# Expert rounds of the MoE stage: semaphore waits thinned on the gather, scatter, matmul, activation and vector streams, with the first round unrolled

A Trainium2 kernel in raw Bass, reviewed for correctness before it was run.

## The reference

~~~python
import jax
import jax.numpy as jnp
from jax import lax
import numpy as np
D_MODEL = 1024
BATCH = 1
SEQ = 512
DEPTH = 1
MEM_LEN = 256
N_ATT_HEADS = 8
ATT_HEAD_DIM = 64
ATT_WIDTH = N_ATT_HEADS * ATT_HEAD_DIM
N_RWKV_HEADS = 8
RWKV_HEAD_DIM = 64
RWKV_WIDTH = N_RWKV_HEADS * RWKV_HEAD_DIM
MIX_WIDTH = ATT_WIDTH + RWKV_WIDTH
MOBA_BLOCK = 256
MOBA_TOP_BLOCKS = 3
MOBA_Q_CHUNK = 16
DECAY_LORA = 64
ICLR_LORA = 64
VRES_LORA = 32
GATE_LORA = 128
RWKV_GN_EPS = 64e-5
N_MEM_HEADS = 4
MEM_HEAD_DIM = D_MODEL // N_MEM_HEADS
N_EXPERTS = 32
N_EXPERT_GROUPS = 8
EXPERTS_PER_GROUP = N_EXPERTS // N_EXPERT_GROUPS
TOP_K = 2
D_EXPERT = 512
MOE_ROW_BLOCK = 128
LN_EPS = 1e-5
RMS_EPS = 1e-6
NEG_INF = -1e30
DEEPNORM_ALPHA = (2 * DEPTH) ** 0.25
DEEPNORM_BETA = (8 * DEPTH) ** -0.25
SHIFT_COLS = 3 * RWKV_WIDTH + DECAY_LORA + ICLR_LORA + GATE_LORA
IN_COLS = 3 * ATT_WIDTH + SHIFT_COLS
RWKV_SPLITS = (RWKV_WIDTH, 2 * RWKV_WIDTH, 3 * RWKV_WIDTH, 3 * RWKV_WIDTH + DECAY_LORA, 3 * RWKV_WIDTH + DECAY_LORA + ICLR_LORA)
kernel_name = 'hybrid_moba_rwkv7_moe_deepnorm'
def layer_norm(x, g, b):
    xf = x.astype(jnp.float32)
    mu = jnp.mean(xf, -1, keepdims=True)
    var = jnp.mean(jnp.square(xf - mu), -1, keepdims=True)
    return ((xf - mu) * lax.rsqrt(var + LN_EPS) * g + b).astype(x.dtype)
def alibi_slopes(n_heads):
    return 2.0 ** (-8.0 * jnp.arange(1, n_heads + 1, dtype=jnp.float32) / n_heads)
def token_shift(z):
    return jnp.pad(z, ((0, 0), (1, 0), (0, 0)))[:, :-1]
def moba_attention(q, k, v):
    B, S, H, hd = q.shape
    nb = -(-S // MOBA_BLOCK)
    s_pad = nb * MOBA_BLOCK
    ksel = max(1, min(MOBA_TOP_BLOCKS, nb - 1))
    pad = ((0, 0), (0, 0), (0, s_pad - S), (0, 0))
    qh = jnp.pad(q.transpose(0, 2, 1, 3), pad) * hd ** -0.5
    kh = jnp.pad(k.transpose(0, 2, 1, 3), pad)
    vh = jnp.pad(v.transpose(0, 2, 1, 3), pad)
    kb = kh.reshape(B, H, nb, MOBA_BLOCK, hd)
    vb = vh.reshape(B, H, nb, MOBA_BLOCK, hd)
    kmean = jnp.mean(kb, axis=3)
    slopes = alibi_slopes(H)[None, :, None, None]
    bi = jnp.arange(B)[:, None, None, None]
    hi = jnp.arange(H)[None, :, None, None]
    blk_ids = jnp.arange(nb)
    offs = jnp.arange(MOBA_BLOCK)
    n_sel = ksel * MOBA_BLOCK
    def chunk(start):
        cur = start // MOBA_BLOCK
        pos_q = start + jnp.arange(MOBA_Q_CHUNK)
        qc = lax.dynamic_slice(qh, (0, 0, start, 0), (B, H, MOBA_Q_CHUNK, hd))
        gate = jnp.einsum('bhqd,bhnd->bhqn', qc, kmean)
        gate = jnp.where(blk_ids < cur, gate, NEG_INF)
        _, idx = lax.top_k(gate, ksel)
        valid = jnp.arange(ksel) < cur
        k_sel = kb[bi, hi, idx]
        v_sel = vb[bi, hi, idx]
        s_sel = jnp.einsum('bhqd,bhqnld->bhqnl', qc, k_sel)
        dist_sel = pos_q[:, None, None] - (idx[..., None] * MOBA_BLOCK + offs)
        s_sel = jnp.where(valid[:, None], s_sel - slopes[..., None] * dist_sel, NEG_INF)
        k_own = lax.dynamic_slice(kh, (0, 0, cur * MOBA_BLOCK, 0), (B, H, MOBA_BLOCK, hd))
        v_own = lax.dynamic_slice(vh, (0, 0, cur * MOBA_BLOCK, 0), (B, H, MOBA_BLOCK, hd))
        dist_own = pos_q[:, None] - (cur * MOBA_BLOCK + offs)[None, :]
        s_own = jnp.einsum('bhqd,bhld->bhql', qc, k_own)
        s_own = jnp.where(dist_own >= 0, s_own - slopes * dist_own, NEG_INF)
        logits = jnp.concatenate([s_sel.reshape(B, H, MOBA_Q_CHUNK, n_sel), s_own], axis=-1)
        p = jax.nn.softmax(logits, axis=-1)
        p_sel = p[..., :n_sel].reshape(B, H, MOBA_Q_CHUNK, ksel, MOBA_BLOCK)
        p_own = p[..., n_sel:]
        return (jnp.einsum('bhqnl,bhqnld->bhqd', p_sel, v_sel)
                + jnp.einsum('bhql,bhld->bhqd', p_own, v_own))
    starts = jnp.arange(0, s_pad, MOBA_Q_CHUNK)
    out = lax.map(chunk, starts)
    out = out.transpose(1, 2, 0, 3, 4).reshape(B, H, s_pad, hd)[:, :, :S]
    return out.transpose(0, 2, 1, 3)
def rwkv7_recurrence(r, w, k, v, a, b):
    B, S, H, hd = r.shape
    def step(state, inp):
        r_t, w_t, k_t, v_t, a_t, b_t = inp
        sa = jnp.einsum('bhij,bhj->bhi', state, a_t)
        state = (state * w_t[:, :, None, :] + sa[..., None] * b_t[:, :, None, :]
                 + v_t[..., None] * k_t[:, :, None, :])
        return state, jnp.einsum('bhij,bhj->bhi', state, r_t)
    xs = tuple(t.transpose(1, 0, 2, 3) for t in (r, w, k, v, a, b))
    _, y = lax.scan(step, jnp.zeros((B, H, hd, hd), jnp.float32), xs)
    return y.transpose(1, 0, 2, 3)
def rwkv7_time_mix(r, k, v, zw, za, zg, w0, w_decay_up, a0, w_iclr_up, w_gate_up,
                   k_k, k_a, r_k, lnx_g, lnx_b):
    B, S, _ = r.shape
    H, hd = N_RWKV_HEADS, RWKV_HEAD_DIM
    log_w = -jax.nn.softplus(-(w0 + jnp.tanh(zw) @ w_decay_up)) - 0.5
    decay = jnp.exp(-jnp.exp(log_w))
    a = jax.nn.sigmoid(a0 + za @ w_iclr_up)
    g = jax.nn.sigmoid(zg) @ w_gate_up
    heads = lambda t: t.reshape(B, S, H, hd)
    kk = heads(k * k_k)
    kk = kk * lax.rsqrt(jnp.maximum(jnp.sum(kk * kk, -1, keepdims=True), 1e-24))
    k = heads(k * (1.0 + (a - 1.0) * k_a))
    r, v, a = heads(r), heads(v), heads(a)
    y = rwkv7_recurrence(r, heads(decay), k, v, -kk, kk * a)
    mu = jnp.mean(y, -1, keepdims=True)
    var = jnp.mean(jnp.square(y - mu), -1, keepdims=True)
    y = ((y - mu) * lax.rsqrt(var + RWKV_GN_EPS)).reshape(B, S, RWKV_WIDTH) * lnx_g + lnx_b
    bonus = (jnp.sum(r * k * r_k, -1, keepdims=True) * v).reshape(B, S, RWKV_WIDTH)
    return (y + bonus) * g
def memory_cross_attention(x, mem, w_q, w_kv, w_o):
    B, S, D = x.shape
    q = (x @ w_q).reshape(B, S, N_MEM_HEADS, MEM_HEAD_DIM).astype(jnp.float32)
    kv = (mem @ w_kv).reshape(B, mem.shape[1], 2, N_MEM_HEADS, MEM_HEAD_DIM).astype(jnp.float32)
    s = jnp.einsum('bshd,bmhd->bhsm', q, kv[:, :, 0]) * MEM_HEAD_DIM ** -0.5
    p = jax.nn.softmax(s, axis=-1)
    o = jnp.einsum('bhsm,bmhd->bshd', p, kv[:, :, 1]).reshape(B, S, D).astype(x.dtype)
    return o @ w_o
def route(xf, w_router, b_router):
    s = jax.nn.sigmoid((xf @ w_router).astype(jnp.float32))
    sel = s + b_router.astype(jnp.float32)
    grp = jnp.sum(lax.top_k(sel.reshape(-1, N_EXPERT_GROUPS, EXPERTS_PER_GROUP), 2)[0], -1)
    g_best = jnp.argmax(grp, axis=-1)
    in_grp = (jnp.arange(N_EXPERTS) // EXPERTS_PER_GROUP)[None, :] == g_best[:, None]
    _, e_idx = lax.top_k(jnp.where(in_grp, sel, NEG_INF), TOP_K)
    w = jnp.take_along_axis(s, e_idx, axis=-1)
    return e_idx, w / jnp.sum(w, -1, keepdims=True)
def moe_ffn(xf, e_idx, gate, w_gate, w_up, w_down):
    N, D = xf.shape
    A = N * TOP_K
    eid = e_idx.reshape(-1)
    tok = jnp.repeat(jnp.arange(N), TOP_K)
    gt = gate.reshape(-1)
    order = jnp.argsort(eid)
    eid_s, tok_s, gt_s = eid[order], tok[order], gt[order]
    counts = jnp.bincount(eid, length=N_EXPERTS)
    off = jnp.cumsum(counts) - counts
    pcounts = (counts + MOE_ROW_BLOCK - 1) // MOE_ROW_BLOCK * MOE_ROW_BLOCK
    pend = jnp.cumsum(pcounts)
    poff = pend - pcounts
    dest = poff[eid_s] + (jnp.arange(A) - off[eid_s])
    M = A + N_EXPERTS * MOE_ROW_BLOCK
    n_blk = M // MOE_ROW_BLOCK
    row_tok = jnp.full((M,), N, jnp.int32).at[dest].set(tok_s.astype(jnp.int32))
    row_gate = jnp.zeros((M,), xf.dtype).at[dest].set(gt_s)
    blk_expert = jnp.minimum(jnp.searchsorted(pend, jnp.arange(n_blk) * MOE_ROW_BLOCK, side='right'), N_EXPERTS - 1)
    x_rows = jnp.concatenate([xf, jnp.zeros((1, D), xf.dtype)], 0)[row_tok]
    x_rows = x_rows.reshape(n_blk, MOE_ROW_BLOCK, D)
    def expert_block(args):
        xb, e = args
        h = jax.nn.silu(xb @ w_gate[e]) * (xb @ w_up[e])
        return h @ w_down[e]
    y = lax.map(expert_block, (x_rows, blk_expert)).reshape(M, D)
    return jax.ops.segment_sum(y * row_gate[:, None], row_tok, num_segments=N + 1)[:N]
def setup_inputs(seed: int = 0) -> dict:
    key = jax.random.key(seed)
    ks = iter(jax.random.split(key, 40))
    f32 = jnp.float32
    def nrm(shape, scale):
        return jax.random.normal(next(ks), shape, f32) * scale
    def unif(shape, lo, hi):
        return jax.random.uniform(next(ks), shape, f32, lo, hi)
    beta = DEEPNORM_BETA
    rv = 3 * ATT_WIDTH + 2 * RWKV_WIDTH
    col_scale = (jnp.ones((IN_COLS,), f32).at[2 * ATT_WIDTH:3 * ATT_WIDTH].set(beta)
                 .at[rv:rv + RWKV_WIDTH].set(beta))
    kv_scale = jnp.concatenate([jnp.ones((D_MODEL,), f32), jnp.full((D_MODEL,), beta, f32)])
    dm1 = max(DEPTH - 1, 0)
    return {
        'x': nrm((BATCH, SEQ, D_MODEL), 1.0),
        'mem': nrm((BATCH, MEM_LEN, D_MODEL), 1.0),
        'w_in': nrm((DEPTH, D_MODEL, IN_COLS), D_MODEL ** -0.5) * col_scale,
        'w_in_vres': nrm((dm1, D_MODEL, VRES_LORA), D_MODEL ** -0.5),
        'mu_shift': unif((DEPTH, SHIFT_COLS), 0.0, 1.0),
        'mu_vres': unif((dm1, VRES_LORA), 0.0, 1.0),
        'w0': unif((DEPTH, RWKV_WIDTH), -3.0, 0.0),
        'w_decay_up': nrm((DEPTH, DECAY_LORA, RWKV_WIDTH), 0.5 * DECAY_LORA ** -0.5),
        'a0': nrm((DEPTH, RWKV_WIDTH), 0.1),
        'w_iclr_up': nrm((DEPTH, ICLR_LORA, RWKV_WIDTH), ICLR_LORA ** -0.5),
        'v0': nrm((dm1, RWKV_WIDTH), 0.1),
        'w_vres_up': nrm((dm1, VRES_LORA, RWKV_WIDTH), VRES_LORA ** -0.5),
        'w_gate_up': nrm((DEPTH, GATE_LORA, RWKV_WIDTH), GATE_LORA ** -0.5),
        'k_k': 0.85 + nrm((DEPTH, RWKV_WIDTH), 0.05),
        'k_a': 1.0 + nrm((DEPTH, RWKV_WIDTH), 0.05),
        'r_k': nrm((DEPTH, N_RWKV_HEADS, RWKV_HEAD_DIM), 0.1),
        'lnx_g': 1.0 + nrm((DEPTH, RWKV_WIDTH), 0.05),
        'lnx_b': nrm((DEPTH, RWKV_WIDTH), 0.02),
        'attn_out_g': 1.0 + nrm((DEPTH, ATT_WIDTH), 0.05),
        'w_out': nrm((DEPTH, MIX_WIDTH, D_MODEL), beta * MIX_WIDTH ** -0.5),
        'w_mem_q': nrm((DEPTH, D_MODEL, D_MODEL), D_MODEL ** -0.5),
        'w_mem_kv': nrm((DEPTH, D_MODEL, 2 * D_MODEL), D_MODEL ** -0.5) * kv_scale,
        'w_mem_o': nrm((DEPTH, D_MODEL, D_MODEL), beta * D_MODEL ** -0.5),
        'w_router': nrm((D_MODEL, N_EXPERTS), D_MODEL ** -0.5),
        'b_router': nrm((N_EXPERTS,), 0.01),
        'w_exp_gate': nrm((DEPTH, N_EXPERTS, D_MODEL, D_EXPERT), D_MODEL ** -0.5),
        'w_exp_up': nrm((DEPTH, N_EXPERTS, D_MODEL, D_EXPERT), D_MODEL ** -0.5),
        'w_exp_down': nrm((DEPTH, N_EXPERTS, D_EXPERT, D_MODEL), beta * D_EXPERT ** -0.5),
        'ln_g': 1.0 + nrm((DEPTH, 3, D_MODEL), 0.05),
        'ln_b': nrm((DEPTH, 3, D_MODEL), 0.02),
    }
def reference(x, mem, w_in, w_in_vres, mu_shift, mu_vres, w0, w_decay_up, a0, w_iclr_up,
              v0, w_vres_up, w_gate_up, k_k, k_a, r_k, lnx_g, lnx_b, attn_out_g, w_out,
              w_mem_q, w_mem_kv, w_mem_o, w_router, b_router, w_exp_gate, w_exp_up,
              w_exp_down, ln_g, ln_b):
    B, S, D = x.shape
    f32 = jnp.float32
    v_first = None
    for l in range(DEPTH):
        w_comb = w_in[l] if l == 0 else jnp.concatenate([w_in[l], w_in_vres[l - 1]], axis=1)
        z = x @ w_comb
        att = z[..., :3 * ATT_WIDTH].astype(f32).reshape(B, S, 3, N_ATT_HEADS, ATT_HEAD_DIM)
        o_att = moba_attention(att[:, :, 0], att[:, :, 1], att[:, :, 2])
        o_att = (o_att * lax.rsqrt(jnp.mean(o_att * o_att, -1, keepdims=True) + RMS_EPS)
                 * attn_out_g[l].reshape(N_ATT_HEADS, ATT_HEAD_DIM)).reshape(B, S, ATT_WIDTH)
        zs = z[..., 3 * ATT_WIDTH:3 * ATT_WIDTH + SHIFT_COLS].astype(f32)
        zs = zs + (token_shift(zs) - zs) * mu_shift[l]
        r, kr, vr, zw, za, zg = jnp.split(zs, RWKV_SPLITS, axis=-1)
        if l == 0:
            v_first = vr
        else:
            zv = z[..., 3 * ATT_WIDTH + SHIFT_COLS:].astype(f32)
            zv = zv + (token_shift(zv) - zv) * mu_vres[l - 1]
            vr = vr + (v_first - vr) * jax.nn.sigmoid(v0[l - 1] + zv @ w_vres_up[l - 1])
        o_rwkv = rwkv7_time_mix(r, kr, vr, zw, za, zg, w0[l], w_decay_up[l], a0[l], w_iclr_up[l],
                                w_gate_up[l], k_k[l], k_a[l], r_k[l], lnx_g[l], lnx_b[l])
        mix = jnp.concatenate([o_att, o_rwkv], axis=-1).astype(x.dtype)
        x = layer_norm(DEEPNORM_ALPHA * x + mix @ w_out[l], ln_g[l, 0], ln_b[l, 0])
        x = layer_norm(DEEPNORM_ALPHA * x + memory_cross_attention(x, mem, w_mem_q[l], w_mem_kv[l], w_mem_o[l]),
                       ln_g[l, 1], ln_b[l, 1])
        xf = x.reshape(B * S, D)
        e_idx, gate = route(xf, w_router, b_router)
        y = moe_ffn(xf, e_idx, gate.astype(x.dtype), w_exp_gate[l], w_exp_up[l], w_exp_down[l])
        x = layer_norm(DEEPNORM_ALPHA * x + y.reshape(B, S, D), ln_g[l, 2], ln_b[l, 2])
    return x
_drawn_inputs = setup_inputs
def setup_inputs(seed=0):
    import zlib
    import numpy as np
    out = dict(_drawn_inputs(seed))
    spreads = {}
    factors = {'lnx_b': 3.293, 'a0': 3.931, 'k_k': 2.723, 'lnx_g': 2.779}
    for name, (base, spread) in spreads.items():
        noise = np.random.default_rng([zlib.crc32(name.encode()), seed]).standard_normal(out[name].shape)
        drawn = base * np.exp(spread * noise) if base else spread * noise
        out[name] = jnp.asarray(drawn.astype(out[name].dtype))
    for name, factor in factors.items():
        out[name] = (out[name] * factor).astype(out[name].dtype)
    return out
~~~

## The kernel before

This version passed the check below.

Parts that the change does not touch are left out, as marked.

~~~python
from contextlib import ExitStack
import concourse.bass as bass
from concourse import mybir
ALU = mybir.AluOpType
ACT = mybir.ActivationFunctionType
F32 = mybir.dt.float32
I32 = mybir.dt.int32
U32 = mybir.dt.uint32
AX_X = mybir.AxisListType.X
P = 128
S = 512
D = 1024
KT = D // P
NT = S // P
MEM = 256
MT = MEM // P
H = 8
HD = 64
W = H * HD
NJ = W // P
CH = 64
NC = S // CH
MH = 4
MHD = D // MH
NE = 32
NGRP = 8
EPG = NE // NGRP
DE = 512
FT = DE // P
CAP = 64
TOP_K = 2
OFF = 1 << 20
NEG = -1e30
LN_EPS = 1e-5
RMS_EPS = 1e-6
GN_EPS = 64e-5
ALPHA = 2.0 ** 0.25
DECAY = 0.6065306597126334
ATT0 = 3 * W
SLOT = KT * 512
ROWS = {}
# ... lines 42 to 46 left out
NROWS = _n
def hybrid_decoder_trunk(nc, x, mem, w_in, mu_shift, w0, w_decay_up, a0, w_iclr_up, w_gate_up, k_k, k_a,
# ... lines 49 to 51 left out
    with ctx:
        def sb(name, shape, dt=F32):
            return ctx.enter_context(nc.sbuf_tensor(name, shape, dt))
        def sem(name):
            return ctx.enter_context(nc.semaphore(name))
        part_sems = []
        def part_sem(name):
            part_sems.append(nc.alloc_semaphore(name=name))
# ... lines 60 to 68 left out
        bank = [ctx.enter_context(nc.psum_tensor(f"bank{i}", [P, 512], F32)) for i in range(8)]
# ... lines 70 to 84 left out
        def finish_early(t):
            out_done = sem("out_done")
            with nc.Block() as block:
                @block.sync
                def _(sp):
# ... lines 90 to 100 left out
        GL, GK, GR, GV, GAV, GAQ, GAK, GKV, GO, GQ, GMO = 0, 1, 2, 3, 4, 5, 6, 7, 11, 13, 15
# ... lines 102 to 109 left out
        A = ExitStack()
        with A:
            def sa(name, shape, dt=F32):
                return A.enter_context(nc.sbuf_tensor(name, shape, dt))
# ... lines 114 to 124 left out
            with A1:
                def s1(name, shape, dt=F32):
                    return A1.enter_context(nc.sbuf_tensor(name, shape, dt))
# ... lines 128 to 161 left out
                def wait_bank_free(eng, n):
                    if n >= 8:
# ... lines 164 to 166 left out
                        else:
                            eng.wait_ge({"dec": dec_read, "icl": icl_read, "nrm": nrm_read}[kind], j + 1)
                with nc.Block() as block:
                    @block.sync
                    def _(sp):
# ... lines 172 to 208 left out
                    def _(pe):
# ... lines 210 to 225 left out
                        for n, (kind, j) in enumerate(jobs):
# ... lines 227 to 236 left out
                            elif kind == "dec":
                                pe.wait_ge(up_here, 48)
                                pe.wait_ge(tanh_done, 1)
                                nc.tensor.matmul(dst[:, :], wup[0:64, j * P:(j + 1) * P], lf[0:64, :],
                                                 start=True, stop=True).then_inc(job_full, 1)
                            elif kind == "icl":
                                pe.wait_ge(shifted, 1)
                                nc.tensor.matmul(dst[:, :], wup[64:128, j * P:(j + 1) * P], lf[64:128, :],
                                                 start=True, stop=True).then_inc(job_full, 1)
                            else:
                                pe.wait_ge(sq_done, j + 1)
                                nc.tensor.matmul(dst[:, :], blkones[:, :], sq[:, j, :],
                                                 start=True, stop=True).then_inc(job_full, 1)
                    @block.scalar
                    def _(act):
# ... lines 252 to 376 left out
            with A2:
                def s2(name, shape, dt=F32):
                    return A2.enter_context(nc.sbuf_tensor(name, shape, dt))
                NG = (NC // 2) * 2
# ... lines 381 to 404 left out
                with nc.Block() as block:
# ... lines 406 to 413 left out
                    def _(pe):
# ... lines 415 to 431 left out
                        for n in range(NG):
# ... lines 433 to 447 left out
                            for p in range(2):
                                for cp in range(2):
                                    c = 2 * cpair + cp
                                    cs = slice(c * CH, (c + 1) * CH)
                                    for i, left in enumerate((bt, kt_)):
                                        for hp in range(2):
                                            j = 2 * quad + p
                                            o = (2 * p + i) * 2 * CH
                                            ins = nc.tensor.matmul(bank[hp][half[cp], o:o + 2 * CH],
                                                                   left[half[hp], j, cs], ar[half[hp], :, j, cs],
                                                                   start=True, stop=True)
                                            if (p, cp, i) == (1, 1, 1):
                                                ins.then_inc(g_full, 1)
                            if n:
                                pe.wait_ge(y_done, 2 * n)
                            for p in range(2):
                                for cp in range(2):
                                    c = 2 * cpair + cp
                                    cs = slice(c * CH, (c + 1) * CH)
                                    for hp in range(2):
                                        j = 2 * quad + p
                                        ins = nc.tensor.matmul(bank[2 + hp][half[cp], p * CH:(p + 1) * CH],
                                                               ar[half[hp], 0, j, cs], bt[half[hp], j, cs],
                                                               start=True, stop=True)
                                        if (p, cp) == (1, 1):
                                            ins.then_inc(nt_full, 1)
# ... lines 474 to 476 left out
                            for u, (p, hp) in enumerate(units):
                                for cp in range(2):
                                    ins = nc.tensor.matmul(bank[4 + cp][half[cp], u * CH:(u + 1) * CH],
                                                           gg[half[cp], b, hp, p, 1, 0, :],
                                                           tm[half[cp], b, p, 2, hp * CH:(hp + 1) * CH],
                                                           start=True, stop=True)
                                    if u == 3:
                                        ins.then_inc(akv_full, 1)
                            pe.wait_ge(nt_masked, 2 * n + 2)
                            for m in range(6):
# ... lines 487 to 493 left out
                                if m < 5:
                                    for u in range(4):
                                        for which in ((0, 1) if m < 4 else (0,)):
                                            for cp in range(2):
                                                o = (2 * u + which) * CH
                                                ins = nc.tensor.matmul(bank[cp][half[cp], o:o + CH],
                                                                       power(1 - which, cp, u),
                                                                       power(which, cp, u), start=True, stop=True)
                                                if u == 3 and which == (1 if m < 4 else 0):
                                                    ins.then_inc(sq_full, 1)
# ... lines 504 to 507 left out
                                for u in range(4):
                                    for cp in range(2):
                                        o = 2 * u * CH
                                        ins = nc.tensor.matmul(bank[2 + cp][half[cp], o:o + 2 * CH],
                                                               power(0, cp, u), ux[half[cp], b, u, :, :],
                                                               start=True, stop=True)
                                        if u == 3:
                                            ins.then_inc(ax_full, 1)
                            fill(3 * n + 1)
                            pe.wait_ge(ax_added, 12 * n + 12)
                            for u, (p, hp) in enumerate(units):
                                hs_ = slice(hp * CH, (hp + 1) * CH)
                                for kind in range(4):
                                    for cp in range(2):
                                        r, o = half[cp], (4 * p + kind) * CH
                                        dst = bank[cp][half[hp], o:o + CH]
                                        M, U = ux[r, b, u, 0, :], ux[r, b, u, 1, :]
# ... lines 525 to 532 left out
                            for cp in range(2):
# ... lines 534 to 539 left out
                                for p in range(2):
                                    for hp in range(2):
                                        j = 2 * quad + p
                                        s_in = st[half[hp], j, c % 2, :]
                                        nc.tensor.matmul(bank[base + hp][half[hp], p * CH:(p + 1) * CH],
                                                         ft[half[hp], cp, p, :], s_in, start=True, stop=True)
                                for p in range(2):
                                    for hp in range(2):
                                        j = 2 * quad + p
                                        s_in = st[half[hp], j, c % 2, :]
                                        ins = nc.tensor.matmul(bank[base + hp][half[hp], (2 + p) * CH:(3 + p) * CH],
                                                               s_in, rr[half[hp], cp, p, :], start=True, stop=True)
                                ins.then_inc(sy_full, 1)
                    @block.scalar
# ... lines 554 to 650 left out
            with A3:
                def s3(name, shape, dt=F32):
                    return A3.enter_context(nc.sbuf_tensor(name, shape, dt))
# ... lines 654 to 678 left out
                NOUT = NJ
                qunits = [(h, q) for h in range(H) for q in range(NT)]
                LAG = 2
# ... lines 682 to 686 left out
                def mfill_after(h):
                    return [NOUT + h // 2] if h % 2 == 1 else []
                with nc.Block() as block:
                    @block.sync
                    def _(sp):
# ... lines 692 to 697 left out
                    def _(pool):
                        link(pool, pool.iota(dist[:, :], pattern=[[1, 512]], base=-384, channel_multiplier=-1,
                                             allow_small_or_imprecise_dtypes=True))
                        pool.affine_select(out=dist[:, :], in_=dist[:, :], compare_op=ALU.is_ge, fill=NEG,
                                           base=384, pattern=[[-1, 512]], channel_multiplier=1)\
                            .then_inc(dist_done, 1)
                    @block.tensor
                    def _(pe):
# ... lines 706 to 726 left out
                        for j in range(NJ):
                            nc.tensor.matmul(bank[j][:, :], blkones[:, :], bt[:, j, :], start=True, stop=True)\
                                .then_inc(mu_full, 1)
                        pe.wait_ge(mem_here, 16)
# ... lines 731 to 739 left out
                        for j in range(NJ):
                            pe.wait_ge(ysq_done, j + 1)
                            nc.tensor.matmul(bank[j][:, :], blkones[:, :], ysq[:, j % 2, :], start=True, stop=True)\
                                .then_inc(var_full, 1)
                        mfill(1)
                        for j in range(NJ):
                            if j:
                                pe.wait_ge(bon_read, j)
                                pe.wait_ge(gate_read, j)
                            nc.tensor.matmul(bank[4][:, :], blkones[:, :], rf[:, j, :], start=True, stop=True)\
                                .then_inc(bon_full, 1)
                            nc.tensor.matmul(bank[5][:, :], wg[:, j * P:(j + 1) * P], sgz[:, :], start=True, stop=True)\
                                .then_inc(gate_full, 1)
                            if j in (1, 2):
                                mfill(j + 1)
                        def scores(n):
# ... lines 756 to 762 left out
                            nc.tensor.matmul(bank[n % 3][:, 0:nk], qT[r, j, q * P:(q + 1) * P], kT[r, j, 0:nk],
                                             start=True, stop=True).then_inc(s_full, 1)
                        def values(n):
                            h, q = qunits[n]
# ... lines 767 to 992 left out
        B = ExitStack()
        with B:
            def sB(name, shape, dt=F32):
                return B.enter_context(nc.sbuf_tensor(name, shape, dt))
# ... lines 997 to 1001 left out
            qm_full, qm_read = sem("qm_full"), sem("qm_read")
            with nc.Block() as block:
                @block.sync
                def _(sp):
# ... lines 1006 to 1080 left out
            mu_ = [(h, t) for h in range(MH) for t in range(NT)]
            with nc.Block() as block:
                @block.tensor
                def _(pe):
# ... lines 1085 to 1184 left out
            xs_rows = nc.dram_tensor("xs_rows", (S, D), F32, kind="Internal").ap()
            table = nc.dram_tensor("table", (S * NE, 4), I32, kind="Internal").ap()
# ... lines 1187 to 1195 left out
            with nc.Block() as block:
# ... lines 1197 to 1213 left out
                def _(pool):
# ... lines 1215 to 1219 left out
                    link(pool, pool.iota(from_last[:, :], pattern=[[-1, NE]], base=NE, channel_multiplier=0,
                                         allow_small_or_imprecise_dtypes=True))
                    link(pool, pool.iota(eidx[:, :], pattern=[[1, NE]], base=0, channel_multiplier=0,
                                         allow_small_or_imprecise_dtypes=True))
                    link(pool, pool.iota(thresholds[:, :], pattern=[[CAP, S // CAP - 1]], base=CAP,
                                         channel_multiplier=0, allow_small_or_imprecise_dtypes=True))
                    link(pool, pool.memset(ones[:, :], 1.0))
                    link(pool, pool.affine_select(out=before[:, :], in_=ones[:, :], compare_op=ALU.is_gt,
# ... lines 1228 to 1239 left out
                def _(pe):
# ... lines 1241 to 1270 left out
                    pe.wait_ge(oh_done, 1)
                    nc.tensor.matmul(bank[2][:, 0:P], before[:, :], oh[:, 2, :, :], start=True, stop=True)
                    nc.tensor.matmul(bank[2][:, P:2 * P], ones[:, :], oh[:, 2, :, :], start=True, stop=True)\
                        .then_inc(rk_full, 1)
                @block.scalar
# ... lines 1276 to 1287 left out
                def _(dve):
# ... lines 1289 to 1307 left out
                    V = nc.vector
                    link(dve, V.tensor_tensor(sel[:, :, :], aff[:, :, :], brb[:, :].unsqueeze(1)
                                              .to_broadcast([P, NT, NE]), ALU.add))
                    s4 = sel[:, :, :].rearrange("p t (g i) -> p (t g) i", i=EPG)
                    pr6 = pair[:, :, :, :].rearrange("p t g i -> p (t g) i")
                    V.tensor_tensor(pr6[:, :, 0:3], s4[:, :, 0:3], s4[:, :, 1:4], ALU.add)
                    V.tensor_tensor(pr6[:, :, 3:5], s4[:, :, 0:2], s4[:, :, 2:4], ALU.add)
                    link(dve, V.tensor_tensor(pr6[:, :, 5:6], s4[:, :, 0:1], s4[:, :, 3:4], ALU.add))
                    grp, geq, gsel = (g8[:, i, :, :] for i in range(3))
                    link(dve, V.tensor_reduce(grp, pair[:, :, :, :], AX_X, ALU.max))
                    def first_largest(values, n, tmp_, onehot, wts, m):
                        shape = [P, NT, n]
                        link(dve, V.tensor_reduce(m, values, AX_X, ALU.max))
                        link(dve, V.tensor_tensor(tmp_, values, m.unsqueeze(2).to_broadcast(shape), ALU.is_equal))
                        link(dve, V.tensor_tensor(tmp_, tmp_, wts.unsqueeze(1).to_broadcast(shape), ALU.mult))
                        link(dve, V.tensor_reduce(m, tmp_, AX_X, ALU.max))
                        link(dve, V.tensor_tensor(onehot, tmp_, m.unsqueeze(2).to_broadcast(shape), ALU.is_equal))
                    first_largest(grp, NGRP, geq, gsel, from_last[:, NE - NGRP:NE], t1c[:, 0, :])
                    out_, masked, tmp_ = (sc3[:, i, :, :] for i in range(3))
                    gb = gsel.rearrange("p t g -> p (t g)").unsqueeze(2).to_broadcast([P, NT * NGRP, EPG])
                    as4 = lambda v: v.rearrange("p t (g i) -> p (t g) i", i=EPG)
                    link(dve, V.tensor_scalar(as4(out_), gb, 1.0, -NEG, ALU.subtract, ALU.mult))
                    link(dve, V.tensor_tensor(as4(masked), as4(sel[:, :, :]), gb, ALU.mult))
                    link(dve, V.tensor_tensor(masked, masked, out_, ALU.add))
                    first_largest(masked, NE, tmp_, oh[:, 0, :, :], from_last[:, :], t1c[:, 1, :])
                    link(dve, V.scalar_tensor_tensor(masked, oh[:, 0, :, :], 3 * NEG, masked, ALU.mult, ALU.add))
                    first_largest(masked, NE, tmp_, oh[:, 1, :, :], from_last[:, :], t1c[:, 2, :])
                    V.tensor_tensor(oh[:, 2, :, :], oh[:, 0, :, :], oh[:, 1, :, :], ALU.add).then_inc(oh_done, 1)
                    for k in range(TOP_K):
                        link(dve, V.tensor_tensor(tmp_, oh[:, k, :, :], aff[:, :, :], ALU.mult))
                        link(dve, V.tensor_reduce(wsel[:, k, :], tmp_, AX_X, ALU.add))
                    link(dve, V.tensor_tensor(wsel[:, 2, :], wsel[:, 0, :], wsel[:, 1, :], ALU.add))
                    link(dve, V.reciprocal(wsel[:, 2, :], wsel[:, 2, :]))
                    for k in range(TOP_K):
                        V.tensor_tensor(ent[:, :, k, 2].bitcast(F32), wsel[:, k, :], wsel[:, 2, :], ALU.mult)
                    dve.wait_ge(rk_full, 1)
                    cum = bank[2][:, 0:P].rearrange("p (t e) -> p t e", t=NT)
                    tot = bank[2][:, P:2 * P].rearrange("p (t e) -> p t e", t=NT)
                    offs = sc3[:, 0, :, :]
                    link(dve, V.memset(offs[:, 0, :], 0.0))
                    for t in range(1, NT):
                        link(dve, V.tensor_tensor(offs[:, t, :], tot[:, t - 1, :], offs[:, t - 1, :], ALU.add))
                    link(dve, V.tensor_tensor(counts[:, :], tot[:, NT - 1, :], offs[:, NT - 1, :], ALU.add))
                    link(dve, V.tensor_tensor(rank[:, :, :], cum, offs, ALU.add))
                    link(dve, V.tensor_reduce(most_f[:, :], counts[:, :], AX_X, ALU.max))
                    link(dve, V.tensor_scalar(blk_f[:, :], thresholds[:, :], most_f[:, 0:1], None, ALU.is_lt))
                    link(dve, V.tensor_reduce(most_f[:, :], blk_f[:, :], AX_X, ALU.add))
                    link(dve, V.tensor_copy(more_i[:, :], most_f[:, :]))
                    link(dve, V.tensor_scalar(rank[:, :, :], rank[:, :, :], float(NE), None, ALU.mult))
                    link(dve, V.tensor_tensor(rank[:, :, :], rank[:, :, :], eidx[:, :].unsqueeze(1)
                                              .to_broadcast([P, NT, NE]), ALU.add))
                    for k in range(TOP_K):
                        link(dve, V.tensor_tensor(tmp_, oh[:, k, :, :], rank[:, :, :], ALU.mult))
                        link(dve, V.tensor_reduce(dst_f[:, :, k:k + 1], tmp_, AX_X, ALU.add))
                    V.tensor_copy(dst_i[:, :, :], dst_f[:, :, :]).then_inc(ent_done, 1)
            if stop == 5:
                return finish_early(xT[:, 0, :])
        NR = NE // 2
        tabs = sb("tabs", [P, NE, 4], I32)
        halfp = sb("halfp", [P, 3])
        tokc = sb("tokc", [P, 2, 1], I32)
        rowc = sb("rowc", [P, 2, 1], I32)
        gatec = sb("gatec", [P, 2, 1])
        xg = sb("xg", [CAP, 2, D])
        xgT = sb("xgT", [P, 2, KT, CAP])
        sil = sb("sil", [CAP, 2, DE])
        hb = sb("hb", [CAP, 2, DE])
        hT = sb("hT", [P, 2, FT, CAP])
        ye = sb("ye", [P, 2, DE])
        y_rows = nc.dram_tensor("y_rows", (TOP_K * S * 2, D // 2), F32, kind="Internal").ap()
        table_v = table.rearrange("(r e) f -> r e f", e=NE)
        n3 = Norm(2)
        tabs_here, tabs_done, xg_zero = sem("tabs_here"), sem("tabs_done"), sem("xg_zero")
        y_read = [sem(f"y_read{i}") for i in range(NT)]
        out_done = sem("out_done")
        def side_sems(name):
            return [sem(f"{name}{s}") for s in range(2)]
        xg_here, xgt_full, xgt_read = side_sems("xg_here"), side_sems("xgt_full"), side_sems("xgt_read")
        gu_full, sil_done, h_done = side_sems("gu_full"), side_sems("sil_done"), side_sems("h_done")
        ht_full, ht_read, y_full = side_sems("ht_full"), side_sems("ht_read"), side_sems("y_full")
        y_scaled, y_out = side_sems("y_scaled"), side_sems("y_out")
        gate_col, tokc_done, rowc_done = side_sems("gate_col"), side_sems("tokc_done"), side_sems("rowc_done")
        both = (0, 1)
        def further_blocks(eng, body):
            n = eng.value_load(more_i[0:1, 0:1], min_val=0, max_val=S // CAP - 1)
            with eng.If(n > 0):
                with eng.Fori(1, n + 1) as blk:
                    body(blk)
        with nc.Block() as block:
            @block.sync
            def _(sp):
                n3.load(sp)
                def table_in(blk):
                    for h in both:
                        sp.dma_start(tabs[h * CAP:(h + 1) * CAP, :, :], table_v[bass.ds(blk * CAP, CAP), :, :]
                                     ).then_inc(tabs_here, 16)
                def weights(r, i):
                    for s in both:
                        sp.wait_ge(gu_full[s], i)
                        load_expert(sp, 2 * r + s, s, 0)
                        load_expert(sp, 2 * r + s, s, 1)
                        sp.wait_ge(y_full[s], i)
                        load_expert(sp, 2 * r + s, s, 2)
                table_in(0)
                with sp.Fori(1, NR) as r:
                    weights(r, r)
                def block_(blk):
                    for s in both:
                        sp.wait_ge(y_out[s], 16 * NR * blk)
                    table_in(blk)
                    with sp.Fori(0, NR) as r:
                        weights(r, blk * NR + r)
                further_blocks(sp, block_)
            @block.gpsimd
            def _(pool):
                link(pool, pool.memset(halfp[0:CAP, 0:2], 0.0))
                link(pool, pool.memset(halfp[CAP:P, 0:1], 1.0))
                link(pool, pool.memset(halfp[CAP:P, 1:2], 0.0))
                link(pool, pool.memset(halfp[:, 2:3], 1.0))
                pool.memset(xg[:, :, :], 0.0).then_inc(xg_zero, 1)
                zero_i, one_f = halfp[:, 1:2].bitcast(I32), halfp[:, 2:3]
                limit = pool.alloc_register(name="limit")
                limits = pool.alloc_register(name="limits")
                pool.reg_mov(limits, 0)
                def below(rows):
                    pool.reg_add(limit, limits, rows - 1)
                    return limit
                pool.wait_ge(xg_zero, 1)
                def gather(r, i, s):
                    pool.wait_ge(xg_here[s], 16 * i)
                    pool.tensor_tensor(tokc[:, s, :], tabs[:, 2 * r + s, 0:1], zero_i, ALU.add).then_inc(tokc_done[s], 1)
                    pool.wait_ge(tokc_done[s], i + 1)
                    pool.wait_ge(xgt_full[s], i)
                    pool.indirect_dma_start(xg[:, s, :], None, xs_rows[:, :],
                                            bass.IndirectOffsetOnAxis(tokc[0:CAP, s, :].bitcast(U32), 0),
                                            bounds_check=below(S), oob_is_err=False).then_inc(xg_here[s], 16)
                def scatter(r, i, s):
                    pool.wait_ge(y_out[s], 16 * i)
                    pool.wait_ge(y_scaled[s], i)
                    pool.tensor_tensor(rowc[:, s, :], tabs[:, 2 * r + s, 1:2], zero_i, ALU.add).then_inc(rowc_done[s], 1)
                    pool.wait_ge(rowc_done[s], i + 1)
                    pool.tensor_tensor(gatec[:, s, :], tabs[:, 2 * r + s, 2:3].bitcast(F32), one_f, ALU.mult).then_inc(gate_col[s], 1)
                    pool.wait_ge(y_scaled[s], i + 1)
                    pool.indirect_dma_start(y_rows[:, :], bass.IndirectOffsetOnAxis(rowc[:, s, :].bitcast(U32), 0),
                                            ye[:, s, :], None, bounds_check=below(TOP_K * S * 2), oob_is_err=False)\
                        .then_inc(y_out[s], 16)
                def rounds(first):
                    for s in both:
                        gather(0, first, s)
                    with pool.Fori(0, NR - 1) as r:
                        for s in both:
                            gather(r + 1, first + r + 1, s)
                        for s in both:
                            scatter(r, first + r, s)
                    for s in both:
                        scatter(NR - 1, first + NR - 1, s)
                pool.wait_ge(tabs_done, 1)
                rounds(0)
                def block_(blk):
                    pool.wait_ge(xg_zero, 1)
                    pool.wait_ge(tabs_done, blk + 1)
                    rounds(blk * NR)
                further_blocks(pool, block_)
                for s in both:
                    pool.wait_ge(y_out[s], 16 * NR)
            @block.tensor
            def _(pe):
                def turn(dst, src, first):
                    if first:
                        return nc.tensor.matmul(dst, src, ident[0:CAP, 0:CAP], start=True, stop=True)
                    return nc.tensor.transpose(dst, src, ident[0:CAP, 0:CAP])
                def round_(i):
                    for s in both:
                        pe.wait_ge(xg_here[s], 16 * (i + 1))
                        pe.wait_ge(xgt_read[s], i)
                        for k in range(KT):
                            last = turn(bank[s][:, k * CAP:(k + 1) * CAP], xg[:, s, k:D:KT], k == 0)
                        last.then_inc(xgt_full[s], 1)
                    for s in both:
                        pe.wait_ge(xgt_read[s], i + 1)
                        pe.wait_ge(gate_here[s], 16 * (i + 1))
                        pe.wait_ge(up_in[s], 16 * (i + 1))
                        pe.wait_ge(h_done[s], i)
                        for k in range(KT):
                            for m in both:
                                last = nc.tensor.matmul(bank[2 + s][m * CAP:(m + 1) * CAP, :], xgT[:, s, k, :],
                                                        expert_slot(s, m)[:, k * DE:(k + 1) * DE],
                                                        start=(k == 0), stop=(k == KT - 1))
                        last.then_inc(gu_full[s], 1)
                    for s in both:
                        pe.wait_ge(h_done[s], i + 1)
                        pe.wait_ge(ht_read[s], i)
                        for k in range(FT):
                            last = turn(bank[4 + s][:, k * CAP:(k + 1) * CAP], hb[:, s, k:DE:FT], k == 0)
                        last.then_inc(ht_full[s], 1)
                        pe.wait_ge(ht_read[s], i + 1)
                        pe.wait_ge(down_here[s], 16 * (i + 1))
                        pe.wait_ge(y_scaled[s], i)
                        for k in range(FT):
                            for m in both:
                                o = k * D + m * 512
                                last = nc.tensor.matmul(bank[6 + s][m * CAP:(m + 1) * CAP, :], hT[:, s, k, :],
                                                        expert_slot(s, 2)[:, o:o + 512],
                                                        start=(k == 0), stop=(k == FT - 1))
                        last.then_inc(y_full[s], 1)
                with pe.Fori(0, NR) as r:
                    round_(r)
                def block_(blk):
                    with pe.Fori(0, NR) as r:
                        round_(blk * NR + r)
                further_blocks(pe, block_)
            @block.scalar
            def _(act):
                def round_(i):
                    for s in both:
                        act.wait_ge(xgt_full[s], i + 1)
                        nc.scalar.activation(xgT[:, s, :, :].rearrange("p k c -> p (k c)"), bank[s][:, :], ACT.Copy)\
                            .then_inc(xgt_read[s], 1)
                    for s in both:
                        act.wait_ge(gu_full[s], i + 1)
                        act.wait_ge(h_done[s], i)
                        nc.scalar.activation(sil[:, s, :], bank[2 + s][0:CAP, :], ACT.Silu).then_inc(sil_done[s], 1)
                    for s in both:
                        act.wait_ge(y_full[s], i + 1)
                        act.wait_ge(gate_col[s], i + 1)
                        act.wait_ge(y_out[s], 16 * i)
                        nc.scalar.activation(ye[:, s, :], bank[6 + s][:, :], ACT.Copy, scale=gatec[:, s, :])\
                            .then_inc(y_scaled[s], 1)
                with act.Fori(0, NR) as r:
                    round_(r)
                def block_(blk):
                    with act.Fori(0, NR) as r:
                        round_(blk * NR + r)
                further_blocks(act, block_)
            @block.vector
            def _(dve):
                def rows_of(blk):
                    dve.wait_ge(tabs_here, 32 * (blk + 1))
                    nc.vector.tensor_scalar(tabs[:, :, 1], tabs[:, :, 1], 2.0, halfp[:, 0:1], ALU.mult, ALU.add)\
                        .then_inc(tabs_done, 1)
                def round_(i):
                    for s in both:
                        dve.wait_ge(sil_done[s], i + 1)
                        dve.wait_ge(ht_full[s], i)
                        nc.vector.tensor_tensor(hb[:, s, :], bank[2 + s][CAP:P, :], sil[:, s, :], ALU.mult)\
                            .then_inc(h_done[s], 1)
                    for s in both:
                        dve.wait_ge(ht_full[s], i + 1)
                        dve.wait_ge(y_full[s], i)
                        nc.vector.tensor_copy(hT[:, s, :, :].rearrange("p k c -> p (k c)"),
                                              bank[4 + s][:, 0:FT * CAP]).then_inc(ht_read[s], 1)
                dve.wait_ge(xg_zero, 1)
                rows_of(0)
                with dve.Fori(0, NR) as r:
                    round_(r)
                def block_(blk):
                    rows_of(blk)
                    with dve.Fori(0, NR) as r:
                        round_(blk * NR + r)
                further_blocks(dve, block_)
        yb = ring[:, 0:NT * 2 * D].rearrange("p (t k d) -> p t k d", t=NT, k=TOP_K)
        y_v = y_rows.rearrange("(k t h) c -> t k (h c)", k=TOP_K, h=2)
        with nc.Block() as block:
            @block.sync
            def _(sp):
                for t in range(NT):
                    sp.dma_start(yb[:, t, :, :], y_v[t * P:(t + 1) * P, :, :]).then_inc(y_read[t], 16)
                for t in range(NT):
                    sp.wait_ge(n3.shifted, t + 1)
                    sp.dma_start(out[0, t * P:(t + 1) * P, :], x1[:, t, :]).then_inc(out_done, 16)
                sp.wait_ge(out_done, 16 * NT)
            @block.scalar
            def _(act):
                for t in range(NT):
                    n3.root(act, t)
            @block.vector
            def _(dve):
                for t in range(NT):
                    dve.wait_ge(y_read[t], 16)
                    link(dve, nc.vector.tensor_tensor(yb[:, t, 0, :], yb[:, t, 0, :], yb[:, t, 1, :], ALU.add))
                    for hf in range(2):
                        v = slice(hf * 512, (hf + 1) * 512)
                        nc.vector.scalar_tensor_tensor(x1[:, t, v], x1[:, t, v], ALPHA, yb[:, t, 0, v],
                                                       ALU.mult, ALU.add).then_inc(n3.added, 1)
                    n3.statistics(dve, t)
                    if t:
                        n3.scale(dve, t - 1)
                n3.scale(dve, NT - 1)
_INS = ["x", "mem", "w_in", "mu_shift", "w0", "w_decay_up", "a0", "w_iclr_up", "w_gate_up", "k_k", "k_a", "r_k",
        "lnx_g", "lnx_b", "attn_out_g", "w_out", "w_mem_q", "w_mem_kv", "w_mem_o", "w_router", "b_router",
        "w_exp_gate", "w_exp_up", "w_exp_down", "ln_g", "ln_b"]
def kernel(**inputs):
    import numpy as np
    import concourse.bacc as bacc
    from concourse.bass_utils import run_bass_kernel_spmd
    nc = bacc.Bacc("TRN2", target_bir_lowering=False, num_devices=1)
    arrays, args = {}, []
    for name in _INS:
        a = np.ascontiguousarray(inputs[name])
        arrays[f"in_{name}"] = a
        args.append(nc.dram_tensor(f"in_{name}", a.shape, mybir.dt.from_np(a.dtype), kind="ExternalInput").ap())
    out = nc.dram_tensor("out_0", (1, S, D), F32, kind="ExternalOutput").ap()
    hybrid_decoder_trunk(nc, *args, out)
    result = run_bass_kernel_spmd(nc, [arrays], core_ids=[0])
    return result.results[0]["out_0"]
~~~

## The change

The change cuts the number of semaphore waits that Pool, PE, ACT and DVE execute in every expert round. A wait goes when the engine has already waited for the same event, or when another wait it keeps implies that event through a chain of engines. The first round is taken out of the loops on the Pool and tensor streams, so that its waits for a count of zero disappear. The work, its order and all increments are meant to stay the same.

~~~diff
--- before.py
+++ after.py
@@ -1432,38 +1432,42 @@
                 def below(rows):
                     pool.reg_add(limit, limits, rows - 1)
                     return limit
                 pool.wait_ge(xg_zero, 1)
-                def gather(r, i, s):
-                    pool.wait_ge(xg_here[s], 16 * i)
+                def gather(r, i, s, start=False):
+                    if not start:
+                        pool.wait_ge(xgt_full[s], i)
                     pool.tensor_tensor(tokc[:, s, :], tabs[:, 2 * r + s, 0:1], zero_i, ALU.add).then_inc(tokc_done[s], 1)
                     pool.wait_ge(tokc_done[s], i + 1)
-                    pool.wait_ge(xgt_full[s], i)
                     pool.indirect_dma_start(xg[:, s, :], None, xs_rows[:, :],
                                             bass.IndirectOffsetOnAxis(tokc[0:CAP, s, :].bitcast(U32), 0),
                                             bounds_check=below(S), oob_is_err=False).then_inc(xg_here[s], 16)
-                def scatter(r, i, s):
-                    pool.wait_ge(y_out[s], 16 * i)
-                    pool.wait_ge(y_scaled[s], i)
+                def scatter(r, i, s, start=False):
+                    if not start:
+                        pool.wait_ge(y_out[s], 16 * i)
                     pool.tensor_tensor(rowc[:, s, :], tabs[:, 2 * r + s, 1:2], zero_i, ALU.add).then_inc(rowc_done[s], 1)
                     pool.wait_ge(rowc_done[s], i + 1)
                     pool.tensor_tensor(gatec[:, s, :], tabs[:, 2 * r + s, 2:3].bitcast(F32), one_f, ALU.mult).then_inc(gate_col[s], 1)
                     pool.wait_ge(y_scaled[s], i + 1)
                     pool.indirect_dma_start(y_rows[:, :], bass.IndirectOffsetOnAxis(rowc[:, s, :].bitcast(U32), 0),
                                             ye[:, s, :], None, bounds_check=below(TOP_K * S * 2), oob_is_err=False)\
                         .then_inc(y_out[s], 16)
-                def rounds(first):
+                def rounds(first, start=False):
                     for s in both:
-                        gather(0, first, s)
-                    with pool.Fori(0, NR - 1) as r:
+                        gather(0, first, s, start)
+                    for s in both:
+                        gather(1, first + 1, s)
+                    for s in both:
+                        scatter(0, first, s, start)
+                    with pool.Fori(1, NR - 1) as r:
                         for s in both:
                             gather(r + 1, first + r + 1, s)
                         for s in both:
                             scatter(r, first + r, s)
                     for s in both:
                         scatter(NR - 1, first + NR - 1, s)
                 pool.wait_ge(tabs_done, 1)
-                rounds(0)
+                rounds(0, start=True)
                 def block_(blk):
                     pool.wait_ge(xg_zero, 1)
                     pool.wait_ge(tabs_done, blk + 1)
                     rounds(blk * NR)
@@ -1475,43 +1479,42 @@
                 def turn(dst, src, first):
                     if first:
                         return nc.tensor.matmul(dst, src, ident[0:CAP, 0:CAP], start=True, stop=True)
                     return nc.tensor.transpose(dst, src, ident[0:CAP, 0:CAP])
-                def round_(i):
+                def round_(i, start=False):
                     for s in both:
                         pe.wait_ge(xg_here[s], 16 * (i + 1))
-                        pe.wait_ge(xgt_read[s], i)
                         for k in range(KT):
                             last = turn(bank[s][:, k * CAP:(k + 1) * CAP], xg[:, s, k:D:KT], k == 0)
                         last.then_inc(xgt_full[s], 1)
                     for s in both:
                         pe.wait_ge(xgt_read[s], i + 1)
                         pe.wait_ge(gate_here[s], 16 * (i + 1))
                         pe.wait_ge(up_in[s], 16 * (i + 1))
-                        pe.wait_ge(h_done[s], i)
                         for k in range(KT):
                             for m in both:
                                 last = nc.tensor.matmul(bank[2 + s][m * CAP:(m + 1) * CAP, :], xgT[:, s, k, :],
                                                         expert_slot(s, m)[:, k * DE:(k + 1) * DE],
                                                         start=(k == 0), stop=(k == KT - 1))
                         last.then_inc(gu_full[s], 1)
                     for s in both:
                         pe.wait_ge(h_done[s], i + 1)
-                        pe.wait_ge(ht_read[s], i)
                         for k in range(FT):
                             last = turn(bank[4 + s][:, k * CAP:(k + 1) * CAP], hb[:, s, k:DE:FT], k == 0)
                         last.then_inc(ht_full[s], 1)
                         pe.wait_ge(ht_read[s], i + 1)
                         pe.wait_ge(down_here[s], 16 * (i + 1))
-                        pe.wait_ge(y_scaled[s], i)
+                        if not start:
+                            pe.wait_ge(y_scaled[s], i)
                         for k in range(FT):
                             for m in both:
                                 o = k * D + m * 512
                                 last = nc.tensor.matmul(bank[6 + s][m * CAP:(m + 1) * CAP, :], hT[:, s, k, :],
                                                         expert_slot(s, 2)[:, o:o + 512],
                                                         start=(k == 0), stop=(k == FT - 1))
                         last.then_inc(y_full[s], 1)
-                with pe.Fori(0, NR) as r:
+                round_(0, start=True)
+                with pe.Fori(1, NR) as r:
                     round_(r)
                 def block_(blk):
                     with pe.Fori(0, NR) as r:
                         round_(blk * NR + r)
@@ -1524,14 +1527,12 @@
                         nc.scalar.activation(xgT[:, s, :, :].rearrange("p k c -> p (k c)"), bank[s][:, :], ACT.Copy)\
                             .then_inc(xgt_read[s], 1)
                     for s in both:
                         act.wait_ge(gu_full[s], i + 1)
-                        act.wait_ge(h_done[s], i)
                         nc.scalar.activation(sil[:, s, :], bank[2 + s][0:CAP, :], ACT.Silu).then_inc(sil_done[s], 1)
                     for s in both:
                         act.wait_ge(y_full[s], i + 1)
                         act.wait_ge(gate_col[s], i + 1)
-                        act.wait_ge(y_out[s], 16 * i)
                         nc.scalar.activation(ye[:, s, :], bank[6 + s][:, :], ACT.Copy, scale=gatec[:, s, :])\
                             .then_inc(y_scaled[s], 1)
                 with act.Fori(0, NR) as r:
                     round_(r)
@@ -1547,14 +1548,12 @@
                         .then_inc(tabs_done, 1)
                 def round_(i):
                     for s in both:
                         dve.wait_ge(sil_done[s], i + 1)
-                        dve.wait_ge(ht_full[s], i)
                         nc.vector.tensor_tensor(hb[:, s, :], bank[2 + s][CAP:P, :], sil[:, s, :], ALU.mult)\
                             .then_inc(h_done[s], 1)
                     for s in both:
                         dve.wait_ge(ht_full[s], i + 1)
-                        dve.wait_ge(y_full[s], i)
                         nc.vector.tensor_copy(hT[:, s, :, :].rearrange("p k c -> p (k c)"),
                                               bank[4 + s][:, 0:FT * CAP]).then_inc(ht_read[s], 1)
                 dve.wait_ge(xg_zero, 1)
                 rows_of(0)
~~~

## The check

The check is the build for the chip, then a run in the instruction-level simulator with its race detector on. The run must end, and the outputs must be finite and agree with the reference within bounds. The ways it can end:

A. it passes
B. a data race: two accesses to the same memory (SBUF, PSUM or DRAM) that nothing orders, a PSUM bank conflict among them
C. a semaphore race: a wait that different increments can meet, or an increment or clear that is not ordered with a wait and can change what the wait sees
D. deadlock or hang: instructions wait on each other for ever, whether the build finds the cycle, the simulator stops, or the run times out
E. NaN or inf turns up in an output or on the way
F. wrong values: finite, but they differ from the reference by more than the check allows
G. a read of memory that was never written or still holds another tile's data, or an access out of bounds
H. the build refuses the kernel: no space, an operand or instruction that the hardware rules do not allow, or a check of the builder such as low-precision accumulation
I. the chip stops the program with an error

## The review, before the run

The arithmetic and operands are untouched. The questions are whether each dropped wait is still implied, whether any semaphore's next increment can overtake a wait, and whether the unrolled loops cover the same trips. Below, round i is the round in hand, and every chain holds per side s.

**Trips.** Pool formerly ran gather 0, then for r = 0..14 gather r+1 and scatter r, then scatter 15. It now runs gather 0, gather 1, scatter 0, then `pool.Fori(1, NR - 1)` for r = 1..14, then scatter 15. The sequence is the same. PE runs `round_(0, start=True)` and then 1..15. Further blocks call `rounds(blk * NR)` and `round_(blk * NR + r)` without `start`, so they keep the real waits.

**tokc and xg (gather).** `pool.wait_ge(xg_here[s], 16 * i)` is gone. Pool now waits `xgt_full[s] >= i` before it rewrites `tokc`. PE raises that count to i only after `pe.wait_ge(xg_here[s], 16 * i)` in round i-1. Gather i-1 has therefore landed and finished with `tokc`, and the transposes have read `xg`. Two gathers never share `xg_here` in flight.

**rowc, gatec, ye (scatter).** Pool keeps `y_out[s] >= 16 * i`, which protects `rowc`. The dropped `y_scaled >= i` was already waited for by Pool before it issued scatter i-1, so `gatec` is free. ACT lost `y_out >= 16 * i` before it writes `ye`, but keeps `gate_col[s] >= i + 1`. Pool raises that count only after its own `y_out` wait. In round 0 there is no earlier scatter.

**bank[s], bank[2+s], bank[4+s] (PE).** In round i-1 PE already waited `xgt_read >= i`, `h_done >= i` and `ht_read >= i`, each later in that round than the write it guards. The dropped waits repeated them. `h_done` also covers the ACT read of bank[2+s], since DVE waits `sil_done` first. bank[6+s] keeps `y_scaled[s] >= i`; only the zero case is skipped.

**sil.** ACT lost `h_done >= i`. It waits `gu_full >= i + 1`; those matmuls follow PE's round i-1 wait for `h_done >= i`.

**hb.** DVE lost `ht_full >= i`, but waited for exactly that before its round i-1 copy to `hT`.

**hT, least trusted.** DVE lost `y_full >= i`, which said that the down matmuls of round i-1 had read `hT`. What remains is `ht_full >= i + 1`, raised by round i transposes. These come after the down matmuls in PE program order. The Trainium skill's "TensorE: Matmul & The Clock Gate" says matmuls start and end in program order. The passing version already relies on this: one `last.then_inc(gu_full[s], 1)` stands for sixteen matmuls. The chain holds.

**Will the race detector accept chains?** The passing version already needed them. SP reloads gate slots after `gu_full` without waiting on the load's own semaphore. DVE reads bank[2+s] knowing only `sil_done`. ACT overwrites `xgT` on the strength of its previous round's `gu_full` wait.

**Semaphore overtaking, numbers for round i.**
- `xgt_full` reaches i+2 only after gather i+1, which follows Pool's wait for i+1.
- `gu_full` reaches i+2 only after PE saw `h_done` i+1 (so ACT passed its wait) and after the reload of the gate slot (so SP passed its wait).
- `sil_done` and `h_done` reach i+2 only through `gu_full` i+2, after the older waits.
- `y_full` reaches i+2 only after `y_scaled` i+1 and the next down weights.
- `gate_col` reaches i+2 only after `y_out` reaches 16(i+1), and that scatter follows ACT's `y_scaled`.

**Deadlock.** Gather i waited on `xgt_full` before its DMA in any case; only the small `tokc` write moved behind it. Scatter r-1 still precedes gather r+1, so ACT gets its gate column and no new cycle appears.

**Build and memory.** Indices stay in range: `2 * (r + 1) + s` is at most 31. No allocations or dtypes change, no register-valued operand is of a new kind, and no read loses its writer.

Chances: A 92%, B 3%, C 2%, D 1%, E 0.3%, F 0.5%, G 0.2%, H 0.7%, I 0.3%.

Forecast: A

## The result

The version passed the check.

## Which parts matter

Each of these was run through the same check:

- the change without its part at lines 1499 to 1505 (from `pe.wait_ge(ht_read[s], i)`) of the kernel before: passed the check

## Why

The change removes waits, moves one (`xgt_full` on Pool) and unrolls the first round on Pool and PE, so it holds if every removed wait is implied by one that stays and the trips are the same. The claims below are read from the code except where a run is named.

**Offsets of the gather.** The removed wait is `pool.wait_ge(xg_here[s], 16 * i)`. Pool now waits `pool.wait_ge(xgt_full[s], i)` before it rewrites `tokc`. PE makes the i-th increment of `xgt_full` at the end of the transposes of round i-1, after `pe.wait_ge(xg_here[s], 16 * (i + 1))` with i-1 in place of i, which is 16·i. So gather i-1 has landed before its offsets are overwritten.

The move matters as much as the removal. In the old code the `xgt_full` wait stood after the `tokc` write. Had it stayed there with `xg_here` gone, gather i could have overwritten `tokc` while gather i-1 was still reading it. Inside a block, the scatter between them, where there is one, waits only for rounds before i-1. That variant was not run.

**`ye` and the scatter.** ACT lost `act.wait_ge(y_out[s], 16 * i)`. It keeps `act.wait_ge(gate_col[s], i + 1)`, and from round 1 on Pool increments `gate_col` only after its own `pool.wait_ge(y_out[s], 16 * i)`; before scatter 0 there is nothing to wait for. Scatter i-1 has then finished with both `ye` and `rowc`. This now rests on one Pool wait. If that wait moved below the `gatec` write, ACT could rewrite `ye` under a running scatter (not run).

**`hT`.** DVE lost `dve.wait_ge(y_full[s], i)` before it overwrites `hT`. It keeps `dve.wait_ge(ht_full[s], i + 1)`. PE raises that in round i, behind the down matmuls of round i-1 in its own order. The Trainium skill's "TensorE: Matmul & The Clock Gate" says matmuls start and complete in program order, so those reads are over.

**Waits repeated on one engine.** In round i-1 PE already waits for `xgt_read`, `h_done` and `ht_read` at i, since each appears there as `i + 1`. DVE likewise waits `ht_full` at i before its copy of round i-1, and Pool waits `y_scaled` at i before it issues scatter i-1. ACT's dropped `h_done` wait follows from `gu_full` at i+1, whose matmuls come after PE's wait for `h_done` at i.

**Trips.** Pool issues gathers 0 and 1 and scatter 0, then the loop over r = 1..14 issues gathers 2..15 and scatters 1..14, then scatter 15 follows: sixteen of each per side. PE runs round 0 and then 1..15. The calls in `block_` leave `start` false. Had the loops kept their old lower bounds, rounds would have been issued twice and the counts would no longer match (not run).

**What the runs settle.** The kernel before and the full change both passed. The change without its part at lines 1499 to 1505 passed too, so that part, from the `ht_read` wait to the `y_scaled` wait on PE, is not needed for the pass. No run takes the other removals one by one, so their chains stand on the code and on the pass of the whole. Whether the checked input entered `further_blocks` is not shown; it depends on `more_i`, computed at run time.

## On a chip

The pass says nothing about the time gained, and no chip run is shown. The `hT` chain leans on matmuls completing in program order, as cited above. The `tokc` and `ye` chains lean on waiting for the full 16 per DMA, which the skill page "DMA: Bandwidth & Descriptors" gives as the point where all data has landed.

## The review in hindsight

The forecast of A was right. The deciding step was to take each dropped wait and name the kept wait that implies it, above all "Pool raises that count only after its own `y_out` wait" for `ye`, and the `tokc` argument through PE's wait of `16 * i`. The remark that the passing version already relied on such chains also met the doubt about the race detector with lines from the code, though its SP example rests on `load_expert`, whose body is left out.

There is one real gap. The list of semaphores that could be overtaken is not complete: among others, `y_scaled`, `xgt_read`, `ht_full`, `ht_read`, `xg_here` and `y_out` are not worked out, and for `xgt_full` only Pool is treated although ACT waits on it as well. They do close. `y_scaled` reaches i+2 only after `y_full` and `gate_col` reach i+2, so both PE and Pool have passed. `ht_full` reaches i+2 only after PE has seen `ht_read` at i+1. For `xgt_full`, PE has waited `xgt_read` at i+1 before its next round, so ACT has passed.

## What to carry to other kernels

When a change removes semaphore waits, write down for each one the kept wait that implies it and follow the chain of increments with its trip index. Check where the kept wait stands relative to the first write it must guard: here the `xgt_full` wait had to move above the `tokc` write. When a first trip is unrolled, count the trips again, and see that later calls of the same body do not inherit its shortcuts.
